# A change to a kernel

A Trainium2 kernel in raw Bass. Each change is traced through the code before it is run; then its result is given, and at the end why.

## The inputs

From the reference program:

~~~python
D_MODEL = 1024
BATCH = 1
SEQ = 512
DEPTH = 2
CHUNK = 64
LN_EPS = 1e-5
GMLP_HEADS = 4
GMLP_WIDTH = D_MODEL
GMLP_HEAD_DIM = GMLP_WIDTH // GMLP_HEADS
GMLP_BLOCK = 128
POOL_WINDOWS = (2, 4, 8, 16)
POOL_GROUPS = len(POOL_WINDOWS)
POOL_WIDTH = D_MODEL
POOL_GROUP_DIM = POOL_WIDTH // POOL_GROUPS
EVEN_IN = 3 * GMLP_WIDTH + 2 * POOL_WIDTH
EVEN_MIX = GMLP_WIDTH + POOL_WIDTH
MLA_HEADS = 16
MLA_NOPE = 128
MLA_ROPE = 64
MLA_V = 128
MLA_Q_RANK = 256
MLA_KV_RANK = 128
MLA_WIDTH = MLA_HEADS * MLA_V
ODD_IN = MLA_Q_RANK + MLA_KV_RANK + MLA_ROPE + MLA_WIDTH
ROPE_THETA = 10000.0
Q_BLOCK = 128
ATTN_SCALE = (MLA_NOPE + MLA_ROPE) ** -0.5
DEEPNORM_ALPHA = (2.0 * DEPTH) ** 0.25
DEEPNORM_BETA = (8.0 * DEPTH) ** -0.25
N_EVEN = (DEPTH + 1) // 2
N_ODD = DEPTH // 2
D_MIX = D_MODEL
D_RET = D_MIX // 2
D_SB = D_MIX - D_RET
RET_HEADS = 4
RET_HEAD_DIM = D_RET // RET_HEADS
SB_HEADS = 8
SB_HEAD_DIM = D_SB // SB_HEADS
ROPE_BASE = 10000.0
EPS = 1e-6
ADA_SCALE = 0.2
def setup_inputs(seed=0):
    out = dict(first_inputs(seed))
    for name, value in second_inputs(seed + 1).items():
        if name != "x":
            out[name + "_2"] = value
    return out
def setup_inputs(seed=0):
    import zlib
    import numpy as np
    out = dict(_drawn_inputs(seed))
    spreads = {}
    factors = {'ada_b': 8.0,
     'gmlp_norm_g': 8.0,
     'gmlp_norm_b': 8.0,
     'gmlp_bs': 8.0,
     'pool_b': 8.0,
     'pool_scale': 4.383,
     'mla_q_norm_g': 8.0,
     'mla_kv_norm_g': 8.0,
     'norm_g_2': 8.0,
     'b_ada_2': 3.576,
     'final_g_2': 2.809}
    for name, (base, spread) in spreads.items():
        noise = np.random.default_rng([zlib.crc32(name.encode()), seed]).standard_normal(out[name].shape)
        drawn = base * np.exp(spread * noise) if base else spread * noise
        out[name] = __import__('jax').numpy.asarray(drawn.astype(out[name].dtype))
    for name, factor in factors.items():
        out[name] = (out[name] * factor).astype(out[name].dtype)
    return out
~~~

## The kernel

This version passes the check below. Parts that the changes do not touch are left out, as marked.

~~~python
import itertools
from contextlib import ExitStack
import numpy as np
import concourse.bass as bass
from concourse import mybir
F32 = mybir.dt.float32
F32R = mybir.dt.float32r
I32 = mybir.dt.int32
ALU = mybir.AluOpType
ACT = mybir.ActivationFunctionType
AX = mybir.AxisListType
P = 128
D = 1024
S = 512
NB = S // P
DC = D // P
DEPTH = 4
HD = 256
GH = 4
WINDOWS = (2, 4, 8, 16)
PAD = 16
# ... lines 22 to 27 left out
TILE = 2048
HEAD_COLS = 1280
QUARTER = 512
SEC = 8
# ... lines 32 to 41 left out
COL = {}
# ... lines 43 to 46 left out
    COL[_name] = _n
    _n += _k
NCOL = _n
MAT = {}
_m = 0
for _name, _k in (("ident", P), ("ones", P), ("center", P), ("strict", P), ("edge", 4 * PAD)):
    MAT[_name] = _m
# ... lines 54 to 59 stand in the diff
PIECES_WITH = {}
_n = 2 * SEC
# ... lines 62 to 65 left out
def plan_steps():
    steps = []
    st = {"T": 0, "C": 0, "post": 0, "cast": 0, "val": 0, "m": 0, "stat": 0}
    tile_done = {}
# ... lines 70 to 79 stand in the diff
        st["C"] += 1
        d = dict(op="chunk", kind=kind, T=T, C=C, **kw)
        if tmp:
            d["m"] = st["m"]
            st["m"] += 1
        if val:
            d["val"] = st["val"]
            st["val"] += 1
        if cast:
            d["cast"] = st["cast"]
            st["cast"] += 1
        if post:
            st["post"] += 1
        d["post"] = st["post"] if post else None
        if tmp:
            tmp_owner[d["m"]] = st["post"]
        steps.append(d)
        if T is not None:
            tile_done[T] = ("chunk", C + 1)
        return d
    def stat(width, eps, mean, lhs, count_bank, banks, half=None, border=None):
# ... lines 101 to 103 left out
        steps.append(dict(op="stat_cols", **d))
        return d
    def redux(units, aside=False):
# ... lines 107 to 109 left out
    def after_tile(T):
        if T in REDUX_BEHIND:
            redux(REDUX_BEHIND[T])
    def border(l, last):
        ln, both = l < 3, l == 2
# ... lines 115 to 126 left out
        steps.append(dict(op="out_add", l=l - 1, last=last, half=0))
        at = 0
        for part in ("by_gain", "by_bias", "sq_gain", "sum2", "sum1") if both else ("sum2", "sum1"):
# ... lines 130 to 138 left out
        steps.append(dict(op="stat_bcast", **s))
# ... lines 140 to 156 left out
        left = dict(s=s["stat"], rho=both and rho["stat"])
        steps.append(dict(op="border_cols", l=l))
# ... lines 159 to 162 left out
        steps.append(dict(op="out_add", l=l - 1, last=last[-1:], half=1))
# ... lines 164 to 168 left out
        right = dict(s=s["stat"], rho=both and rho["stat"])
        if l < 4:
            steps.append(dict(op="fours", l=l, items=range(1, 2)))
        steps.append(dict(op="stat_bcast", **s))
        if both:
            steps.append(dict(op="fours", l=l, items=range(2, 3)))
            steps.append(dict(op="stat_bcast", **rho))
        if l < 4:
# ... lines 177 to 201 stand in the diff
            chunk("Y", None, g=g, e=e, n=2 * g + e)
    for g in range(4):
        T = begin()
        for sub in range(2):
            chunk("XB", T, n=2 * g + sub, g=g, sub=sub, tmp=False)
# ... lines 207 to 212 left out
    steps.append(dict(op="mixb_split", part=range(6)))
    steps.append(dict(op="out_early"))
    pool_mm(3)
    steps.append(dict(op="mixb_split", part=(6, 7), T=T))
# ... lines 217 to 222 left out
    T = begin()
# ... lines 224 to 227 left out
    T = T + 1
    steps.append(dict(op="qkv_squares"))
    after_tile(T)
    for i in range(8):
        T = begin()
        for sub in range(2):
# ... lines 234 to 254 left out
        steps.append(dict(op="head", h=h))
# ... lines 256 to 261 left out
        T = begin()
# ... lines 263 to 310 left out
        C = st["C"] + (l == 2)
        def out_part(*part):
            steps.append(dict(op="out_part", l=l, T=T, C=C, part=part))
        steps.append(dict(op="att_scores", l=l, u=7, g=base + 7))
        T = begin(late_ada=True, late_low=True)
        out_part(0, 1, 2, 3)
        steps.append(dict(op="stat_bcast", **norm))
        steps.append(dict(op="ret_norm", l=l, u=6, s=norm["stat"]))
        steps.append(dict(op="late_low", T=T, ada=False))
        steps.append(dict(op="mix_split", l=l, high=(6,), low=(6,)))
        steps.append(dict(op="att_mid", l=l, u=7, g=base + 7))
# ... lines 322 to 324 left out
        steps.append(dict(op="stat_bcast", **norm))
        steps.append(dict(op="ret_norm", l=l, u=7, s=norm["stat"]))
        out_part(6)
        steps.append(dict(op="mix_split", l=l, high=(7,), low=(7,)))
# ... lines 329 to 338 left out
def build(nc, wt, adat, colst, matst, rmatst, xt, pos, wst, bst, poolt, decayt, rot, out):
    steps, totals, tile_done, tmp_owner, redux_chunk, head_tile, spare_tiles = plan_steps()
    NT = totals["T"]
    wb, before_in, landed, last_tile = [], [], [], {}
    for T in range(NT):
# ... lines 344 to 350 stand in the diff
        def sem(name):
            return ctx.enter_context(nc.semaphore(name))
# ... lines 353 to 360 left out
        cols = place("cols", [P, NCOL], F32)
        mats = place("mats", [P, NMAT], F32)
        rmats = place("rmats", [P, 4, P], F32R)
        upper = rmats[:, 3, :]
        mod = place("mod", [P, 8 * UNITS], F32)
        red = place("red", [P, 2, 32], F32)
        cond = place("cond", [P, 16], F32)
# ... lines 368 to 370 left out
        h_scale = place("h_scale", [P, DEPTH, DC], F32)
        h_shift = place("h_shift", [P, DEPTH, DC], F32)
# ... lines 373 to 400 left out
        w_raw = [place(f"w_raw{i}", [P, TILE], F32) for i in range(2)]
        w_hi = [place(f"w_hi{i}", [P, TILE], F32R) for i in range(2)]
        w_lo = [place(f"w_lo{i}", [P, TILE], F32R) for i in range(2)]
        ada_raw = place("ada_raw", [P, 2, D], F32)
        acc = place("acc", [P, 2, D], F32)
# ... lines 406 to 417 left out
        ada_first = place("ada_first", [P, 16, D], F32, area)
# ... lines 419 to 498 left out
        bank = ctx.enter_context(nc.psum_tensor("bank", [P, 8, S], F32))
        ident = mats[:, MAT["ident"]:MAT["ident"] + P]
        ones = mats[:, MAT["ones"]:MAT["ones"] + P]
# ... lines 502 to 504 left out
        def col(name, i=0, n=1):
            return cols[:, COL[name] + i:COL[name] + i + n]
        def f(t):
            return t.bitcast(F32)
        cols_in = sem("cols_in")
        const_in = sem("const_in")
        x_landed = [sem(f"x_landed{i}") for i in range(4)]
        rmats_in = sem("rmats_in")
        layer0_in = sem("layer0_in")
        pool_in = sem("pool_in")
# ... lines 515 to 525 stand in the diff
        quarter_done = sem("quarter_done")
# ... lines 527 to 534 left out
        cast_done = sem("cast_done")
# ... lines 536 to 542 stand in the diff
        h_lo_done = sem("h_lo_done")
# ... lines 544 to 631 left out
        SCORE_PLACE = [(1, 0), (1, P), (2, 0), (3, 0)]
        TURN_PLACE = [(4, 0), (4, P), (0, 0), (4, 0)]
        RET_PLACE = [(0, 0), (1, 0), (2, 0), (1, 384)]
# ... lines 635 to 648 left out
        def wait_unit_out(eng, g):
            if g >= 0:
                l, u = g // 8, g % 8
                if u < SP_PAIRS:
                    eng.wait_ge(ao_full, SP_PAIRS * l + u + 1)
# ... lines 654 to 660 stand in the diff
                piece_at[SEC * units[0] + i] = units, i
# ... lines 662 to 667 stand in the diff
            kind, n = tile_done[T]
            eng.wait_ge(chunk_full if kind == "chunk" else pv_full, n)
# ... lines 670 to 685 left out
        def scores_at(i):
            bk, c0 = SCORE_PLACE[i]
# ... lines 688 to 690 left out
        def split_with(T):
            if T in spare_tiles:
                return []
            if T + 1 in spare_tiles:
                return [T + 2]
            tiles = [T + 1] if T + 1 < NT else []
            return tiles + [T + 2] if T + 2 in spare_tiles else tiles
# ... lines 698 to 715 left out
            return 2 * l + half + 1 if l < 2 else 4 * l - 2 + 2 * half
# ... lines 717 to 723 stand in the diff
        BORDER_FOUR = dict(zip((1, 2, 3), FOURS.values()))
        OUT0_FIRST = next(d for d in kinds if d["kind"] == "OUT0")
        OUT1_FIRST = next(d for d in kinds if d["kind"] == "OUT1")
        OUT1_EARLY = 6
        FIRST_TURN = {d["l"]: d for d in kinds if d["kind"] == "VT" and d["u"] == 0}
# ... lines 729 to 734 left out
        LAST_IN_HALVES = [d for d in kinds if d.get("halves")]
        HALF_COUNT = {d["C"]: i + 1 for i, d in enumerate(LAST_IN_HALVES)}
        CHUNK_BANK, RIGHT_BANK, BEFORE_IN_BANK, last_in = {}, {}, {}, {}
        for d in kinds:
            aside = d["kind"] in ("AV", "AG") and d["u"] == 0 or d["kind"] == "QC" and d["n"] >= 2 or d.get("aside")
# ... lines 740 to 745 stand in the diff
                bk = 2
            elif d["kind"] == "AQ" and d["u"] == 1:
                bk = 7
            CHUNK_BANK[d["C"]] = bk
            if d.get("halves"):
# ... lines 751 to 757 left out
        def wait_taken(eng, C):
            if C < 0:
                return
            if direct[C]:
                eng.wait_ge(post_done, post_at[C])
            else:
                eng.wait_ge(chunk_taken, taken(C + 1))
            if C in SPLIT_POST:
                eng.wait_ge(post_done, SPLIT_POST[C])
        POST_VT_BEFORE = {}
        before = None
        post_of = {}
        for d in steps:
            if d["op"] == "chunk" and d["kind"] == "AV":
                POST_VT_BEFORE[d["C"]] = before
            if d["op"] == "chunk" and d["kind"] == "VT":
                before = d["post"]
            if d["op"] == "chunk":
                key = (d["kind"], d.get("l", 0), d.get("n", d.get("u", d.get("h"))), d.get("c", 0))
                post_of[key] = d["post"]
# ... lines 778 to 792 stand in the diff
                if before_in[T] >= 0:
                    sp.wait_ge(w_lo_done, before_in[T] + 1)
                if 2 <= before_in[T] - head_tile <= MH // 2:
                    sp.wait_ge(uv_lo_done, before_in[T] - head_tile - 1)
                if T == spare_tiles[0]:
                    sp.wait_ge(mixb_lo_done, DC)
                    sp.wait_ge(chunk_full, Y_CHUNK[3] + 1)
                elif T == spare_tiles[1]:
                    sp.wait_ge(pv_full, MH)
                elif T == spare_tiles[2]:
                    sp.wait_ge(ro_full, RH)
                n = cols_of[T]
                sp.dma_start(w_raw[wb[T]][:, 0:n], wt[T, :, 0:n]).then_inc(w_landed[wb[T]], 16)
            def pieces(T):
                for q in PIECES_WITH.get(T, ()):
                    if q >= 2 * SEC + 2:
                        sp.wait_ge(ada_done, pieces_summed(q - 1))
                    units, i = piece_at[q]
# ... lines 811 to 813 left out
                    for e, u in enumerate(units):
                        sp.dma_start(ada_raw[n * e:n * e + n, q % 2, :],
                                     adat[SEC * u + i // w, rows, :]).then_inc(ada_landed[q % 2], 16)
            for T in range(NT):
# ... lines 818 to 821 left out
                if T not in spare_tiles:
                    if T - 1 in spare_tiles:
# ... lines 824 to 830 stand in the diff
                if T == head_tile + MH // 2 + DC + 1:
                    wait_tile_done(sp, T - 2)
                    sp.dma_start(decay[:], decayt).then_inc(decay_in, 16)
                    sp.dma_start(rot_c[:], rot[0]).then_inc(decay_in, 16)
                    sp.dma_start(rot_s[:], rot[1]).then_inc(decay_in, 16)
            for half, tok in enumerate(HALVES):
                for n in range(DC):
                    sp.wait_ge(fin_done, DC * half + n + 1)
                    sp.dma_start(out[:, n, tok], outf[:, n, tok]).then_inc(out_done, 16)
            sp.wait_ge(out_done, 32 * DC)
        @block.tensor
        def _(pe):
            def mm3(dst, ah, al, bh, bl, start, stop):
# ... lines 844 to 866 stand in the diff
                            ins = mm3(dst[:, i * HD:(i + 1) * HD], h_hi[:, k, blk], h_lo[:, k, blk],
                                      w_hi[wb[T]][:, w], w_lo[wb[T]][:, w], i == 0 and k == 0, k == DC - 1)
                        if k == DC - 1:
                            ins.then_inc(chunk_full, 1)
            def fours(l, items):
# ... lines 872 to 876 left out
                if 0 in items:
                    pe.wait_ge(w_lo_done, four[-1]["T"] + 1)
# ... lines 879 to 883 left out
                for j in rounds:
                    k, tok = BLOCK[j]
                    pe.wait_ge(h_lo_done, H_BASE[l] + j + 1)
                    for d in order:
                        bk = CHUNK_BANK[d["C"]]
# ... lines 889 to 975 left out
            def out_part(d):
                T, C = d["T"], d["C"]
                for i in d["part"]:
                    k = MIX_ORDER[i]
                    if i == 0:
                        pe.wait_ge(w_lo_done, T + 1)
                        for c in range(2):
                            wait_taken(pe, BEFORE_IN_BANK[C + c])
# ... lines 984 to 990 left out
            def chunk(d, late=False, early=False):
                kind, T, C = d["kind"], d["T"], d["C"]
                between = kind == "AQ" and d["u"] == 1
                if C in IN_FOURS or d.get("halves"):
# ... lines 995 to 1003 stand in the diff
                    wait_taken(pe, before)
                dst = bank[:, CHUNK_BANK[C], :]
                if kind == "redux":
                    n = len(d["units"])
                    pe.wait_ge(quarter_done, 1)
                    pe.wait_ge(ada_done, pieces_summed(SEC * (d["units"][-1] + 1)))
# ... lines 1010 to 1042 left out
                else:
                    order = MIX_ORDER if kind in ("OUT2", "OUT3") else range(DC)
                    for i, k in enumerate(order):
# ... lines 1046 to 1050 left out
                        if kind not in ("OUT2", "OUT3"):
                            wait_h(layer[0], k)
# ... lines 1053 to 1055 left out
                        ins = mm3(dst, w_hi[wb[T]][:, a:a + P], w_lo[wb[T]][:, a:a + P],
                                  h_hi[:, k, :], h_lo[:, k, :], i == 0, i == DC - 1)
                if not early:
                    ins.then_inc(chunk_full, 1)
# ... lines 1060 to 1088 stand in the diff
                if j == 0:
# ... lines 1090 to 1129 left out
            def head_scores(t, i):
# ... lines 1131 to 1138 left out
                bk, c = scores_at(i)
# ... lines 1140 to 1144 left out
            def head_turn(t, i):
# ... lines 1146 to 1150 left out
                bk, c0 = TURN_PLACE[i]
# ... lines 1152 to 1185 left out
                                        skip_group_check=True)
                    ins.then_inc(z_full, 1)
# ... lines 1188 to 1194 stand in the diff
                    layer[0] = d["l"]
                    fours(d["l"], d["items"])
                elif op == "out_half":
                    out_half(d)
                elif op == "columns_of":
# ... lines 1200 to 1205 stand in the diff
                elif op == "spatial_rows":
                    pe.wait_ge(ws_done, 1)
                    pe.matmul(bank[:, 4, :], ones, ws[:].rearrange("p h t -> p (h t)"), start=True,
                              stop=True).then_inc(rows_full, 1)
                elif op == "spatial":
# ... lines 1211 to 1213 left out
                    pe.wait_ge(post_done, post_of["V", 0, h, 1])
# ... lines 1215 to 1228 left out
                elif op == "stat_cols":
# ... lines 1230 to 1241 left out
                    else:
# ... lines 1243 to 1249 left out
                        src = {"q2": kv_sq[:, 0, :], "kv2": kv_sq[:, 1, :], "ret2": ret_sq[:]}[lhs]
# ... lines 1251 to 1326 left out
                elif op == "att_mid":
# ... lines 1328 to 1338 left out
                    else:
# ... lines 1340 to 1344 left out
                        for J in range(NB):
                            bk, c0 = RET_PLACE[J]
# ... lines 1347 to 1366 left out
        def _(act):
            link = chain(act, "act")
            def split_tile(T):
                n = early_columns(T)
                act.wait_ge(w_landed[wb[T]], landed[T])
                j = T - head_tile
                if 2 <= j < MH // 2:
                    act.wait_ge(ql_full, 2 * (j - 1))
                elif j == MH // 2:
                    act.wait_ge(v_full, 2 * (j - 1))
# ... lines 1377 to 1382 stand in the diff
            def high(l, j):
# ... lines 1384 to 1386 left out
                act.activation(h_hi[:, k, tok], t, ACT.Identity, scale=h_scale[:, l, k:k + 1],
                               bias=h_shift[:, l, k:k + 1]).then_inc(h_hi_done, 1)
            def stream(k):
# ... lines 1390 to 1392 left out
                act.activation(x[:, k, :], x[:, k, :], ACT.Identity, scale=col("ln_g", k),
                               bias=col("ln_b", k)).then_inc(x_new, 1)
# ... lines 1395 to 1426 left out
            def split_heads(d):
                kind, src = d["kind"], bank[:, CHUNK_BANK[d["C"]], :]
# ... lines 1429 to 1441 left out
            def chunk(d):
# ... lines 1443 to 1455 left out
                if "m" in d:
                    if d["m"] >= 4:
                        act.wait_ge(post_done, tmp_owner[d["m"] - 4])
                    dst = tmp[:, d["m"] % 4, :]
                src = bank[:, CHUNK_BANK[C], :]
                func, scale, bias = ACT.Copy, 1.0, 0.0
                if kind == "redux":
# ... lines 1463 to 1465 left out
                    dst, src = red[:, g % 2, 0:n], src[:, 0:n]
                elif kind == "Z":
                    func = ACT.Silu
                elif kind == "ZB":
                    act.wait_ge(post_done, post_of["Z", 0, d["n"], 0])
                    func, dst = ACT.Silu, park[:, d["n"], :]
                elif kind == "XB":
# ... lines 1473 to 1476 left out
                    dst = padded[:, d["n"] % 2, PAD:PAD + S]
                elif kind == "Y":
                    func, bias = ACT.Identity, col("pool_b", d["n"])
                elif kind == "QC":
                    dst = qkv[:, d["n"], :]
                elif kind == "SZ":
                    func, dst = ACT.Silu, sz[:, d["n"], :]
                elif kind == "AV":
                    if d["g"] >= 1:
                        act.wait_ge(post_done, POST_VT_BEFORE[d["C"]])
                    dst = v_raw[:]
                elif kind == "AG":
# ... lines 1489 to 1491 left out
                    func, dst = ACT.Silu, ag[:, g % 2, :]
# ... lines 1493 to 1499 stand in the diff
            v_count = 0
# ... lines 1501 to 1508 stand in the diff
                        v_count += 1
                        act.wait_ge(v_var_done, v_count)
                        act.activation(v_sd[:], v_mv[:, :, 1], ACT.Sqrt, bias=col("eps", 0)).then_inc(v_sd_done, 1)
                elif op == "stat_cols":
                    c = columns(d)
                    act.wait_ge(stv_done, d["stat"] + 1)
                    act.activation(st_sd[:, c], st_var[:, c], ACT.Sqrt,
# ... lines 1516 to 1526 stand in the diff
                    act.wait_ge(sums_done, l + 1)
                    for c in d["last"]:
# ... lines 1529 to 1532 left out
                        dst = sqr if c["n"] == DC - 1 else sum1
                        act.activation(dst[:, tok], x[:, c["n"], tok], ACT.Square).then_inc(last_sq, 1)
                elif op == "blocks":
                    blocks(d["l"], d["part"])
                elif op == "mixb_split" and "T" in d:
                    for n in d["part"]:
                        act.wait_ge(post_done, post_of["Y", 0, n, 0])
                        act.activation(mixb_hi[:, n, :], park[:, n, :], ACT.Copy).then_inc(mixb_hi_done, 1)
# ... lines 1541 to 1557 left out
                elif op == "head":
                    t = d["h"]
                    here, ahead, before = 0 <= t < MH, t + 1 < MH, 0 <= t - 1 < MH
                    def exp(i):
                        g = NB * t + i
                        bk, c = scores_at(i)
# ... lines 1564 to 1570 left out
                    def copy_turned(i):
                        g = NB * (t - 1) + i
                        bk, c0 = TURN_PLACE[i]
# ... lines 1574 to 1674 left out
        def _(dve):
            link = chain(dve, "dve")
            def split_tile(T):
                n = early_columns(T)
                dve.wait_ge(w_hi_done, T + 1)
                dve.tensor_tensor(w_lo[wb[T]][:, 0:n], w_raw[wb[T]][:, 0:n], f(w_hi[wb[T]][:, 0:n]),
                                  ALU.subtract).then_inc(w_lo_done, 1)
            def split_late(T, c):
# ... lines 1683 to 1702 stand in the diff
                if k == 0:
                    if g >= 2:
                        dve.wait_ge(cond_spread, 16 + 4)
# ... lines 1706 to 1718 stand in the diff
                                             ALU.add).then_inc(ada_done, 1)
            def ada_pieces(T):
                for q in PIECES_WITH.get(T, ()):
                    ada_piece(q)
            def rope(src, ct, sn, turned, res, half, signal):
# ... lines 1724 to 1729 left out
                dve.tensor_tensor(res, res, turned, ALU.add).then_inc(signal, 1)
# ... lines 1731 to 1742 left out
            def chunk(d):
# ... lines 1744 to 1941 left out
            def h_low(k):
                dve.wait_ge(h_hi_done, k + 1)
                dve.wait_ge(h_v_done, k + 1)
                dve.tensor_tensor(h_lo[:, k, :], tmp[:, 2 + k % 2, :], f(h_hi[:, k, :]),
                                  ALU.subtract).then_inc(h_lo_done, 1)
            def h_columns(l):
# ... lines 1948 to 1950 left out
                link(dve.tensor_scalar(h_scale[:, l, :], scale, 1.0, None, ALU.add))
                if l == 1:
                    link(dve.tensor_tensor(h_shift[:, 1, :], h_scale[:, 1, :], col("ln_b", 0, 8), ALU.mult))
                    link(dve.tensor_tensor(h_shift[:, 1, :], h_shift[:, 1, :], shift, ALU.add))
# ... lines 1955 to 1968 stand in the diff
                    return bank[:, 7, NB * i + c.start:NB * i + c.stop]
# ... lines 1970 to 2086 left out
            dve.tensor_scalar(eps_ln[:], col("eps", 0), 1.0 / ALPHA ** 2, None, ALU.mult)
            for src, dst, w in ((cond[:], cond_four, 4), (cond[:, 8:16], cond_pair, 2)):
                n = P // w
# ... lines 2090 to 2103 stand in the diff
                        ada_pieces(T)
                elif op == "chunk":
                    if d["kind"] == "XB" and d["n"] == 0:
                        dve.wait_ge(sv_full, 2 * GH)
                        dve.wait_ge(sv_taken, 2 * GH)
# ... lines 2109 to 2136 left out
                elif op == "mixb_split":
                    for n in d["part"]:
                        dve.wait_ge(mixb_hi_done, n + 1)
                        dve.tensor_tensor(mixb_lo[:, n, :], park[:, n, :], f(mixb_hi[:, n, :]),
# ... lines 2141 to 2150 stand in the diff
                                      ALU.add).then_inc(quarter_done, 1)
                elif op == "out_add":
# ... lines 2153 to 2304 left out
        def _(pool):
# ... lines 2306 to 2327 left out
            for d in steps:
# ... lines 2329 to 2365 left out
                elif op == "mixb_split":
                    pool.wait_ge(chunk_full, XB_LAST + 1)
                    for n in () if "T" in d else d["part"]:
# ... lines 2369 to 2377 stand in the diff
                                           h_shift[:, 0, k:k + 1], ALU.mult, ALU.add).then_inc(h_v_done, 1)
                elif op == "blocks":
                    l = d["l"]
                    if d["part"] == 0:
                        pool.wait_ge(cols_done, l)
                    for j in (range(0, 3), range(3, HALF_BLOCKS), range(HALF_BLOCKS, ITEMS))[d["part"]]:
# ... lines 2384 to 2388 left out
                        pool.tensor_scalar(tmp[:, 2 + j % 2, tok], t, h_scale[:, l, k:k + 1],
                                           h_shift[:, l, k:k + 1], ALU.mult, ALU.add).then_inc(h_v_done, 1)
# ... lines 2391 to 2466 left out
    wt = np.stack(tiles)
    ada = np.concatenate([A(ada_w), A(w_ada_2)]).reshape(DEPTH, DC, P, 3, D).transpose(0, 3, 1, 2, 4)
    ada = np.ascontiguousarray(ada.reshape(DEPTH * 3 * DC, P, D))
    def col(v):
        return A(v).reshape(-1, P).T
# ... lines 2472 to 2516 left out
~~~

## The check

Each version is built for the chip and then run in the instruction-level simulator with its race detector on. The run must end, and the outputs must be finite and agree with the reference within bounds. A version can fail by a data race, a semaphore race, a deadlock, NaN or inf, wrong values, a read of memory that it has not written, or a refusal by the build. The simulator fills memory that was never written with NaN and refuses most reads of bytes that still belong to an earlier tile.

## Change 1, to the kernel above

~~~diff
--- before.py
+++ after.py
@@ -54,6 +54,9 @@
     _m += _k
 NMAT = _m
 DIRECT_PIECES = (1, 3)
+FIRST_BLOCKS = 5
+X_PARTS = ((0, 2), (2, 4), (4, 5), (5, 8))
+X_PART_OF = {k: i for i, (a, b) in enumerate(X_PARTS) for k in range(a, b)}
 GROUPS = ((0,), (1,), (2, 3, 4, 5), (6, 7, 8, 9), (10, 11))
 GROUP_OF = {u: g for g, units in enumerate(GROUPS) for u in units}
 REDUX_BEHIND = {17: GROUPS[2]}
@@ -70,10 +73,10 @@
     tmp_owner = {}
     redux_chunk = {}
     spare_tiles = []
-    def begin(late_ada=False, late_low=False):
+    def begin(late_ada=False, late_low=False, split=True):
         T = st["T"]
         st["T"] += 1
-        steps.append(dict(op="tile", T=T, late_ada=late_ada, late_low=late_low))
+        steps.append(dict(op="tile", T=T, late_ada=late_ada, late_low=late_low, split=split))
         return T
     def chunk(kind, T, tmp=True, post=True, cast=False, val=False, **kw):
         C = st["C"]
@@ -177,25 +180,39 @@
             steps.append(dict(op="fours", l=l, items=range(3 if both else 2, ITEMS)))
         blocks(2)
         steps[-1].update(right)
+    def head_pair(h, T):
+        return [chunk("V", T, h=h, c=c) for c in range(2)]
+    def split_ahead(T):
+        steps.append(dict(op="split_ahead", T=T))
+    def spatial(h):
+        steps.append(dict(op="spatial", h=h))
     steps.append(dict(op="first_mods"))
-    steps.append(dict(op="h", l=0))
-    for h in range(GH):
-        T = begin()
-        chunk("V", T, h=h, c=0)
-        chunk("V", T, h=h, c=1)
-        if h == 0:
-            steps.append(dict(op="spatial_rows"))
-        else:
-            steps.append(dict(op="spatial", h=h - 1))
-        after_tile(T)
+    steps.append(dict(op="h", l=0, part=0))
+    steps.append(dict(op="first_blocks"))
+    steps.append(dict(op="h", l=0, part=1))
+    both = [begin(split=False), begin()]
+    head_pair(0, both[0])
+    split_ahead(3)
+    steps.append(dict(op="spatial_rows"))
+    head_pair(1, both[1])
+    T = begin(split=False)
+    chunk("V", T, h=2, c=0)
+    split_ahead(4)
+    chunk("V", T, h=2, c=1)
+    spatial(0)
+    after_tile(T)
+    T = begin(split=False)
+    head_pair(3, T)
+    spatial(1)
+    after_tile(T)
     for kind in ("U", "Z", "ZB"):
         for i in range(4):
             T = begin()
             for sub in range(2):
                 d = chunk(kind, T, n=2 * i + sub, sub=sub, tmp=kind != "ZB", post=kind != "ZB",
                           cast=kind == "Z", val=kind == "Z")
-            if kind == "U" and i == 0:
-                steps.insert(len(steps) - 1, dict(op="spatial", h=GH - 1))
+                if kind == "U" and (i, sub) in ((0, 1), (1, 0)):
+                    spatial(2 + i)
             after_tile(T)
     def pool_mm(g):
         for e in range(2):
@@ -344,7 +361,7 @@
         kind = 2 + spare_tiles.index(T) if T in spare_tiles else sum(t not in spare_tiles for t in range(T)) % 2
         wb.append(kind)
         before_in.append(last_tile.get(kind, -1))
-        landed.append(16 + (landed[before_in[T]] if kind in last_tile else 0))
+        landed.append(16 + (landed[before_in[T]] if kind in last_tile else 16 if T < 2 else 0))
         last_tile[kind] = T
     cols_of = {T: HEAD_COLS if head_tile <= T < head_tile + MH // 2 else TILE for T in range(NT)}
     with ExitStack() as ctx:
@@ -515,11 +532,14 @@
         decay_in = sem("decay_in")
         w_landed = [sem(f"w_landed{i}") for i in range(5)]
         w_hi_done = sem("w_hi_done")
+        first_hi = sem("first_hi")
+        first_lo = sem("first_lo")
+        first_sum = sem("first_sum")
         w_lo_done = sem("w_lo_done")
         uv_hi_done = sem("uv_hi_done")
         uv_lo_done = sem("uv_lo_done")
         ada_landed = [sem(f"ada_landed{i}") for i in range(2)]
-        ada_first_landed = [sem(f"ada_first_landed{i}") for i in range(16)]
+        ada_first_landed = [sem(f"ada_first_landed{i}") for i in range(SEC)]
         ada_done = sem("ada_done")
         cond_done = sem("cond_done")
         cond_spread = sem("cond_spread")
@@ -536,7 +556,6 @@
         cols_done = sem("cols_done")
         first_full = sem("first_full")
         first_cols = sem("first_cols")
-        ada_half = sem("ada_half")
         h_t = sem("h_t")
         h_hi_done = sem("h_hi_done")
         h_v_done = sem("h_v_done")
@@ -654,7 +673,7 @@
                 else:
                     eng.wait_ge(ro_full, RH * l + u - SP_PAIRS + 1)
         def pieces_summed(q):
-            return q - sum(i < q for i in DIRECT_PIECES)
+            return q - 2 * SEC
         piece_at = {}
         for units in GROUPS:
             for i in range(SEC * len(units)):
@@ -662,6 +681,13 @@
         ada_in = {}
         for q in range(2 * SEC, SEC * UNITS):
             ada_in[q] = 16 * len(piece_at[q][0]) + ada_in.get(q - 2, 0)
+        FIRST_COLS = (slice(0, FIRST_BLOCKS * P), slice(FIRST_BLOCKS * P, D))
+        FIRST_WEIGHTS = (slice(0, FIRST_BLOCKS * HD), slice(FIRST_BLOCKS * HD, TILE))
+        FIRST_K = (range(FIRST_BLOCKS), range(FIRST_BLOCKS, DC))
+        FIRST_ORDER = [(part, u, k) for part in range(2) for u in range(2) for k in range(SEC)
+                       if part or u or k not in DIRECT_PIECES]
+        def first_summed(part, u):
+            return sum((p, v) <= (part, u) for p, v, k in FIRST_ORDER)
         def wait_tile_done(eng, T):
             if T < 0:
                 return
@@ -717,7 +743,8 @@
         kinds = [d for d in steps if d["op"] == "chunk"]
         Y_CHUNK = {d["g"]: d["C"] for d in kinds if d["kind"] == "Y" and d["e"] == 1}
         AG_CHUNK = {d["g"]: d["C"] for d in kinds if d["kind"] == "AG"}
-        PAIRED = {d["C"] for d in kinds if (d["kind"], d.get("h"), d.get("c")) == ("V", 0, 0)}
+        PAIRED = [d for d in kinds if d["kind"] == "V" and d["h"] < 2 and d["c"] == 0]
+        IN_PAIRS = {d["C"] + c for d in PAIRED for c in range(2)}
         FOURS = {d["C"]: kinds[i:i + 4] for i, d in enumerate(kinds) if (d["kind"], d.get("n", d.get("u"))) in
                  (("QC", 0), ("AQ", 0))}
         IN_FOURS = {C + i for C in FOURS for i in range(4)}
@@ -740,6 +767,8 @@
             bk = d["C"] % 2
             if aside:
                 bk = 6 if aside == 6 else 2 + d.get("sub", 0)
+            elif d["kind"] == "V":
+                bk = 2 * (d["h"] % 2) + d["c"]
             elif d["kind"] == "SZ":
                 bk = 1 - d["sub"]
             elif d is OUT0_FIRST or d is OUT3_SECOND:
@@ -778,15 +807,32 @@
         @block.sync
         def _(sp):
             sp.dma_start(cols[:], colst).then_inc(cols_in, 16)
-            sp.dma_start(w_raw[0][:], wt[0]).then_inc(w_landed[0], 16)
-            for i in range(2 * SEC):
-                sp.dma_start(ada_first[:, i, :], adat[i]).then_inc(ada_first_landed[i], 16)
+            def weights(T, part):
+                c = FIRST_WEIGHTS[part]
+                sp.dma_start(w_raw[T][:, c], wt[T, :, c]).then_inc(w_landed[T], 16)
+            def ada_pair(i, part):
+                c = FIRST_COLS[part]
+                sp.dma_start(ada_first[:, 2 * i:2 * i + 2, c],
+                             adat[2 * i:2 * i + 2, :, c].rearrange("i p d -> p i d")).then_inc(ada_first_landed[i], 16)
+            def features(i):
+                k = slice(*X_PARTS[i])
+                sp.dma_start(x[:, k, :], xt[:, k, :]).then_inc(x_landed[i], 16)
+            weights(0, 0)
+            for i in range(SEC):
+                ada_pair(i, 0)
                 if i == 0:
                     sp.dma_start(mats[:], matst).then_inc(const_in, 16)
                     sp.dma_start(rmats_raw[:], rmatst).then_inc(rmats_in, 16)
-            for i in range(4):
-                sp.dma_start(x[:, 2 * i:2 * i + 2, :], xt[:, 2 * i:2 * i + 2, :]).then_inc(x_landed[i], 16)
-            sp.dma_start(w_raw[1][:], wt[1]).then_inc(w_landed[1], 16)
+            for i in range(3):
+                features(i)
+            weights(1, 0)
+            for i in range(SEC // 2):
+                ada_pair(i, 1)
+            weights(0, 1)
+            features(3)
+            for i in range(SEC // 2, SEC):
+                ada_pair(i, 1)
+            weights(1, 1)
             sp.dma_start(ws[:], wst).then_inc(layer0_in, 16)
             sp.dma_start(bs[:], bst).then_inc(layer0_in, 16)
             def load(T):
@@ -824,7 +870,8 @@
                         pieces(T - 2)
                     pieces(T - 1)
                 if T == 4:
-                    sp.wait_ge(ada_done, pieces_summed(2 * SEC))
+                    sp.wait_ge(first_sum, len(FIRST_ORDER))
+                    sp.wait_ge(first_full, 4)
                     sp.dma_start(poolw[:], poolt).then_inc(pool_in, 16)
                 if T == spare_tiles[0]:
                     sp.dma_start(posi[:], pos.partition_broadcast(P)).then_inc(layer0_in, 16)
@@ -844,23 +891,21 @@
                 pe.matmul(dst, ah, bl, start=start, stop=False, skip_group_check=True)
                 pe.matmul(dst, al, bh, start=False, stop=False, skip_group_check=True)
                 return pe.matmul(dst, ah, bh, start=False, stop=stop, skip_group_check=True)
-            def keep_busy(n):
+            def keep_busy(n, bk):
                 for i in range(n):
-                    pe.matmul(bank[:, 3, :], upper, rmats[:].rearrange("p a b -> p (a b)"), start=True, stop=True)
+                    pe.matmul(bank[:, bk, :], upper, rmats[:].rearrange("p a b -> p (a b)"), start=True, stop=True)
             h_seen = [0]
             def wait_h(l, k):
                 if 8 * l + k + 1 > h_seen[0]:
                     h_seen[0] = 8 * l + k + 1
                     pe.wait_ge(h_lo_done, h_seen[0])
             layer = [0]
-            def chunk_pair(d):
+            def chunk_pair(d, ks):
                 T, C = d["T"], d["C"]
-                for c in range(2):
-                    wait_taken(pe, BEFORE_IN_BANK[C + c])
-                for k in range(DC):
-                    wait_h(layer[0], k)
+                for k in ks:
+                    wait_h(0, k)
                     for c in range(2):
-                        dst = bank[:, (C + c) % 2, :]
+                        dst = bank[:, CHUNK_BANK[C + c], :]
                         for i in range(2):
                             blk = slice((2 * c + i) * P, (2 * c + i + 1) * P)
                             w = slice(k * HD, (k + 1) * HD)
@@ -995,9 +1040,11 @@
                     return
                 if kind == "VT" and d["u"] == 0 and not late:
                     return
-                if C in PAIRED:
-                    return chunk_pair(d)
-                if C - 1 in PAIRED or kind in ("OUT2", "OUT3") and d["n"] < 2:
+                if C == PAIRED[0]["C"]:
+                    for pair in PAIRED:
+                        pe.wait_ge(w_lo_done, pair["T"] + 1)
+                        chunk_pair(pair, FIRST_K[1])
+                if C in IN_PAIRS or kind in ("OUT2", "OUT3") and d["n"] < 2:
                     return
                 before = BEFORE_IN_BANK[C]
                 if before >= 0:
@@ -1060,29 +1107,36 @@
             def first_mods():
                 pe.wait_ge(cond_done, 1)
                 for i in DIRECT_PIECES:
-                    pe.wait_ge(ada_first_landed[i], 16)
-                    for j in range(DC):
+                    pe.wait_ge(ada_first_landed[i // 2], 16)
+                    for j in FIRST_K[0]:
                         pe.matmul(bank[:, 6, j:j + 1], ada_first[:, i, j * P:(j + 1) * P], cond[:, i:i + 1],
                                   start=i == DIRECT_PIECES[0] and j == 0, stop=False, skip_group_check=True)
                 pe.wait_ge(const_in, 16)
-                pe.wait_ge(ada_done, pieces_summed(SEC))
-                for j in range(DC):
+                pe.wait_ge(first_sum, first_summed(0, 0))
+                for j in FIRST_K[0]:
                     ins = pe.matmul(bank[:, 6, j:j + 1], acc[:, 0, j * P:(j + 1) * P], ones[:, 0:1],
                                     start=False, stop=True, skip_group_check=True)
                 ins.then_inc(first_full, 1)
                 pe.wait_ge(masks_done, 1)
                 pe.wait_ge(upper_done, 1)
-                keep_busy(22)
-                for half, bk in ((0, 7), (1, 4)):
-                    if half == 0:
-                        pe.wait_ge(ada_half, 1)
-                    else:
-                        pe.wait_ge(ada_done, pieces_summed(2 * SEC))
-                    for j in range(4 * half, 4 * half + 4):
-                        ins = pe.matmul(bank[:, bk, j:j + 1], acc[:, 1, j * P:(j + 1) * P], ones[:, 0:1],
-                                        start=True, stop=True)
-                    ins.then_inc(first_full, 1)
-                keep_busy(4)
+                keep_busy(9, 3)
+                first_sums(0, 1, 7)
+                keep_busy(4, 3)
+            def first_sums(part, u, bk):
+                pe.wait_ge(first_sum, first_summed(part, u))
+                for j in FIRST_K[part]:
+                    ins = pe.matmul(bank[:, bk, j:j + 1], acc[:, u, j * P:(j + 1) * P], ones[:, 0:1],
+                                    start=True, stop=True)
+                ins.then_inc(first_full, 1)
+            def first_blocks():
+                pe.wait_ge(first_lo, 1)
+                chunk_pair(PAIRED[0], FIRST_K[0])
+                pe.wait_ge(first_lo, 2)
+                chunk_pair(PAIRED[1], FIRST_K[0][:-1])
+                first_sums(1, 0, 6)
+                chunk_pair(PAIRED[1], FIRST_K[0][-1:])
+                first_sums(1, 1, 7)
+                keep_busy(8, 5)
             def head_qr(j):
                 T = head_tile + j
                 pe.wait_ge(w_lo_done, T + 1)
@@ -1188,7 +1242,8 @@
             for d in steps:
                 op = d["op"]
                 if op == "tile":
-                    pe.wait_ge(w_lo_done, d["T"] + 1)
+                    if d["T"] >= 2:
+                        pe.wait_ge(w_lo_done, d["T"] + 1)
                 elif op == "chunk":
                     chunk(d)
                 elif op == "fours":
@@ -1200,6 +1255,8 @@
                     columns_of(d)
                 elif op == "first_mods":
                     first_mods()
+                elif op == "first_blocks":
+                    first_blocks()
                 elif op == "gain_sums":
                     pe.wait_ge(gain_part_done, 1)
                     pe.matmul(bank[:, 7, 0:3], ones, gain_part[:], start=True, stop=True).then_inc(gain_full, 1)
@@ -1377,6 +1434,10 @@
                 else:
                     wait_tile_done(act, before_in[T])
                 act.activation(w_hi[wb[T]][:, 0:n], w_raw[wb[T]][:, 0:n], ACT.Copy).then_inc(w_hi_done, 1)
+            def split_first(T, part, signal):
+                c = FIRST_WEIGHTS[part]
+                act.wait_ge(w_landed[T], 16 * (part + 1))
+                act.activation(w_hi[T][:, c], w_raw[T][:, c], ACT.Copy).then_inc(signal, 1)
             def split_late(T, c):
                 act.wait_ge(v_full, 2 * (T - head_tile - 1))
                 act.activation(w_hi[wb[T]][:, c], w_raw[wb[T]][:, c], ACT.Copy).then_inc(uv_hi_done, 1)
@@ -1493,7 +1554,7 @@
                 act.activation(dst, src, func, scale=scale, bias=bias).then_inc(chunk_taken, 1)
             act.wait_ge(cols_in, 16)
             act.activation(cond[:], col("c", 0, 16), ACT.Silu).then_inc(cond_done, 1)
-            split_tile(0)
+            split_first(0, 0, first_hi)
             act.wait_ge(rmats_in, 16)
             act.activation(rmats[:, 0:3, :].rearrange("p a b -> p (a b)"), rmats_raw[:, 0:3 * P],
                            ACT.Copy).then_inc(masks_done, 1)
@@ -1501,8 +1562,13 @@
             for d in steps:
                 op = d["op"]
                 if op == "tile":
-                    for T in split_with(d["T"]):
+                    for T in split_with(d["T"]) if d["split"] else ():
                         split_tile(T)
+                elif op == "split_ahead":
+                    split_tile(d["T"])
+                elif op == "first_blocks":
+                    split_first(1, 0, first_hi)
+                    split_first(0, 1, w_hi_done)
                 elif op == "chunk":
                     chunk(d)
                     if d["kind"] == "V":
@@ -1516,11 +1582,13 @@
                                    bias=eps_ln[:] if d["mean"] else eps_rho[:] if d["lhs"] == "derived" else
                                    col("eps", d["eps"])).then_inc(sts_done, 1)
                 elif op == "h" and d["l"] == 0:
-                    for k in range(DC):
-                        act.wait_ge(first_cols, k // 4 + 1)
-                        act.wait_ge(x_landed[k // 2], 16)
+                    for k in FIRST_K[d["part"]]:
+                        act.wait_ge(first_cols, d["part"] + 1)
+                        act.wait_ge(x_landed[X_PART_OF[k]], 16)
                         act.activation(h_hi[:, k, :], x[:, k, :], ACT.Identity, scale=h_scale[:, 0, k:k + 1],
                                        bias=h_shift[:, 0, k:k + 1]).then_inc(h_hi_done, 1)
+                    if d["part"] == 1:
+                        split_first(1, 1, w_hi_done)
                 elif op == "out_add":
                     l, half = d["l"], d["half"]
                     tok = HALVES[half]
@@ -1683,20 +1751,27 @@
                 dve.wait_ge(uv_hi_done, T - head_tile - 1)
                 dve.tensor_tensor(w_lo[wb[T]][:, c], w_raw[wb[T]][:, c], f(w_hi[wb[T]][:, c]),
                                   ALU.subtract).then_inc(uv_lo_done, 1)
+            def split_first(T, part, ready, signal):
+                c = FIRST_WEIGHTS[part]
+                dve.wait_ge(ready, T + 1)
+                dve.tensor_tensor(w_lo[T][:, c], w_raw[T][:, c], f(w_hi[T][:, c]), ALU.subtract).then_inc(signal, 1)
+            def first_piece(i):
+                part, u, k = FIRST_ORDER[i]
+                c = FIRST_COLS[part]
+                dve.wait_ge(ada_first_landed[(SEC * u + k) // 2], 16 * (part + 1))
+                src, w = ada_first[:, SEC * u + k, c], cond[:, k:k + 1]
+                if k == 0:
+                    dve.tensor_scalar(acc[:, u, c], src, w, None, ALU.mult).then_inc(first_sum, 1)
+                else:
+                    dve.wait_ge(first_sum, i)
+                    dve.scalar_tensor_tensor(acc[:, u, c], src, w, acc[:, u, c], ALU.mult,
+                                             ALU.add).then_inc(first_sum, 1)
             def ada_piece(q):
-                if q in DIRECT_PIECES:
-                    return
                 units, k = piece_at[q]
                 u, g = units[0], GROUP_OF[units[0]]
-                if q < 2 * SEC:
-                    dve.wait_ge(ada_first_landed[q], 16)
-                    src = ada_first[:, q, :]
-                else:
-                    dve.wait_ge(ada_landed[q % 2], ada_in[q])
-                    src = ada_raw[:, q % 2, :]
-                if len(units) == 1:
-                    c = cond[:, k:k + 1]
-                elif len(units) == 2:
+                dve.wait_ge(ada_landed[q % 2], ada_in[q])
+                src = ada_raw[:, q % 2, :]
+                if len(units) == 2:
                     c = cond_pair[:, k // 2, k % 2:k % 2 + 1]
                 else:
                     c = cond_four[:, 8 * (u // 6) + k // 4, k % 4:k % 4 + 1]
@@ -1706,13 +1781,8 @@
                     if g >= 4:
                         dve.wait_ge(chunk_full, redux_chunk[g - 2] + 1)
                     elif g >= 2:
-                        dve.wait_ge(first_full, 1 if g == 2 else 3)
+                        dve.wait_ge(first_full, 3 if g == 2 else 4)
                     dve.tensor_scalar(acc[:, g % 2, :], src, c, None, ALU.mult).then_inc(ada_done, 1)
-                elif q == 2 * SEC - 1:
-                    dve.wait_ge(ada_done, pieces_summed(q))
-                    for half, signal in ((slice(0, QUARTER), ada_half), (slice(QUARTER, D), ada_done)):
-                        dve.scalar_tensor_tensor(acc[:, 1, half], src[:, half], c, acc[:, 1, half], ALU.mult,
-                                                 ALU.add).then_inc(signal, 1)
                 else:
                     dve.wait_ge(ada_done, pieces_summed(q))
                     dve.scalar_tensor_tensor(acc[:, g % 2, :], src, c, acc[:, g % 2, :], ALU.mult,
@@ -1955,14 +2025,14 @@
                 else:
                     link(dve.tensor_copy(h_shift[:, l, :], shift))
                 dve.tensor_tensor(h_scale[:, l, :], h_scale[:, l, :], gain, ALU.mult).then_inc(cols_done, 1)
-            def first_columns():
-                dve.wait_ge(first_full, 1)
-                dve.tensor_tensor(h_shift[:, 0, :], bank[:, 6, 0:DC], col("ada_b", 0, DC), ALU.add)
-                for half, bk in ((0, 7), (1, 4)):
-                    j = slice(4 * half, 4 * half + 4)
-                    dve.wait_ge(first_full, 2 + half)
-                    dve.scalar_tensor_tensor(h_scale[:, 0, j], bank[:, bk, j], 1.0, col("ada_b", DC + 4 * half, 4),
-                                             ALU.add, ALU.add).then_inc(first_cols, 1)
+            def first_columns(part):
+                j = slice(FIRST_K[part][0], FIRST_K[part][-1] + 1)
+                scale_b = slice(COL["ada_b"] + DC + j.start, COL["ada_b"] + DC + j.stop)
+                dve.wait_ge(first_full, 2 * part + 1)
+                dve.tensor_tensor(h_shift[:, 0, j], bank[:, 6, j], col("ada_b", j.start, j.stop - j.start), ALU.add)
+                dve.wait_ge(first_full, 2 * part + 2)
+                dve.scalar_tensor_tensor(h_scale[:, 0, j], bank[:, 7, j], 1.0, cols[:, scale_b],
+                                         ALU.add, ALU.add).then_inc(first_cols, 1)
             def statistics(d):
                 si, w, c = d["stat"], 1.0 / d["width"], columns(d)
                 def held(i):
@@ -2090,14 +2160,15 @@
                 for e in range(w):
                     for i in range(w):
                         dve.tensor_copy(dst[n * e:n * e + n, :, i], src[n * i:n * i + n, :]).then_inc(cond_spread, 1)
-            split_tile(0)
-            for q in range(2 * SEC):
-                ada_piece(q)
+            split_first(0, 0, first_hi, first_lo)
+            left, right = first_summed(0, 1), first_summed(1, 0)
+            for i in range(left):
+                first_piece(i)
             for d in steps:
                 op = d["op"]
                 if op == "tile":
                     T = d["T"]
-                    if not d["late_low"]:
+                    if d["split"] and not d["late_low"]:
                         for t in split_with(T):
                             split_tile(t)
                     if not d["late_ada"]:
@@ -2141,10 +2212,26 @@
                                           ALU.subtract).then_inc(mixb_lo_done, 1)
                     if "T" in d:
                         ada_pieces(d["T"])
-                elif op == "h" and d["l"] == 0:
-                    first_columns()
-                    for k in range(DC):
+                elif op == "split_ahead":
+                    split_tile(d["T"])
+                elif op == "h" and d["part"] == 0:
+                    first_columns(0)
+                    for k in FIRST_K[0]:
                         h_low(k)
+                        if 1 <= k < FIRST_BLOCKS - 1:
+                            first_piece(left + k - 1)
+                elif op == "first_blocks":
+                    split_first(1, 0, first_hi, first_lo)
+                    for i in range(left + FIRST_BLOCKS - 2, right):
+                        first_piece(i)
+                    split_first(0, 1, w_hi_done, w_lo_done)
+                    for i in range(right, len(FIRST_ORDER)):
+                        first_piece(i)
+                    first_columns(1)
+                elif op == "h" and d["part"] == 1:
+                    for k in FIRST_K[1]:
+                        h_low(k)
+                    split_first(1, 1, w_hi_done, w_lo_done)
                     dve.wait_ge(layer0_in, 32)
                     dve.memset(ws[64:P, :, 0:64], 0.0).then_inc(ws_done, 1)
                     dve.tensor_reduce(quarter[:], ident.rearrange("p (e r) -> p e r", e=4), AX.X,
@@ -2369,9 +2456,9 @@
                         pool.wait_ge(post_done, post_of["Y", 0, n, 0])
                         cast(mixb_hi[:, n, :], park[:, n, :]).then_inc(mixb_hi_done, 1)
                 elif op == "h" and d["l"] == 0:
-                    for k in range(DC):
-                        pool.wait_ge(first_cols, k // 4 + 1)
-                        pool.wait_ge(x_landed[k // 2], 16)
+                    for k in FIRST_K[d["part"]]:
+                        pool.wait_ge(first_cols, d["part"] + 1)
+                        pool.wait_ge(x_landed[X_PART_OF[k]], 16)
                         if k >= 2:
                             pool.wait_ge(h_lo_done, k - 1)
                         pool.tensor_scalar(tmp[:, 2 + k % 2, :], x[:, k, :], h_scale[:, 0, k:k + 1],
~~~

### Trace

1. The hunks, in diff order:
   - Constants: `FIRST_BLOCKS = 5`, `X_PARTS`, `X_PART_OF`.
   - `begin` gains `split`. The plan is reordered to first_mods, h part 0, first_blocks, h part 1, tiles 0 and 1, V0, split_ahead(3), rows, V1, tile 2 and so on. `spatial` moves one head later.
   - `landed` starts at 32 for T < 2.
   - New semaphores `first_hi`, `first_lo`, `first_sum`. `ada_first_landed` shrinks from 16 to 8, and `ada_half` goes.
   - `pieces_summed` is rebased. `FIRST_COLS`, `FIRST_WEIGHTS`, `FIRST_K`, `FIRST_ORDER` are added. V banks become `2 * (h % 2) + c`.
   - SP: wt[0], wt[1] and the ada pieces load in two parts each. The poolw wait changes.
   - PE: `chunk_pair` over ks, `first_sums` in banks 6 and 7, keep_busy in banks 3 and 5.
   - ACT, DVE, Pool: `split_first`, `first_piece`, `first_columns(part)`, h in two parts.

2. `FIRST_ORDER` counts. Part 0, u 0 skips k 1 and 3, leaving 6 entries; u 1 adds 8, making 14. Part 1 adds 8 and 8, making 22 and 30. So `first_summed` gives 6, 14, 22, 30, with left = 14 and right = 22. DVE runs 0–13 before the loop, 14–16 beside k = 1, 2, 3, then 17–21, then 22–29. None is skipped or doubled. Each `acc` update waits `first_sum >= i`, or starts its own column range at k == 0. Part 0 writes columns 0:640 and part 1 writes 640:1024. The direct pieces are multiplied on PE for j 0–4 only, and part 1 includes k 1 and 3. The arithmetic is complete.

3. Can the startup chain deadlock? PE needs first_sum 6 and 14 (before the DVE loop), then gives first_full 1 and 2. DVE gives first_cols 1; ACT and Pool make h 0–4; DVE makes h_lo 1–5. Pool at k waits `h_lo_done >= k - 1`, which an earlier trip supplies. `first_lo` 2 needs `first_hi` 2, which ACT gives right after h part 0. DVE's `split_first(0, 1, ...)` needs w_hi_done 1, ACT's next instruction. PE gives first_full 3 at sum 22 and 4 at sum 30, DVE gives first_cols 2, and h 5–7 follow. ACT's `split_first(1, 1, w_hi_done)` makes w_hi_done 2, DVE makes w_lo_done 2, and PE's second half of pair 1 proceeds. No cycle appears.

4. Weight columns: `FIRST_WEIGHTS[0]` is 0:1280, and k = 4 ends at 5·256 = 1280, so first_lo covers every block in `FIRST_K[0]`. Start occurs at k == 0 and chunk_full at k == 7; two pairs give 4 increments. `C in IN_PAIRS` returns for C = 0 to 3.

5. PSUM. Does PE rewrite bank 6 or 7 under the DVE reader? `first_columns(0)` reads columns 0–4 of bank 6 after first_full 1 and of bank 7 after first_full 2, ahead on DVE of piece 21. PE returns to bank 6 only after first_sum 22, and to bank 7 only after 30. It has also passed h_lo_done, which depends on that DVE read. New writes touch columns 5–7; `start` clears bits, not data. The V1 accumulation opens bank 3 at k 0 after keep_busy on the same engine, and the later dummy uses bank 5. The shown accesses are ordered. The spatial matmuls' banks are on lines left out.

6. Tiles after the first. Tile 1 splits 2, split_ahead gives 3 and 4, and tile 4 splits 5, so each is split once. For `split_tile(3)` ACT waits tile 1 done, chunk_full 4, which PE raises without needing V0 or V1 taken. The load of tile 2 waits w_lo_done 1; landed[2] is 16 + 32 = 48. The counts agree.

7. Ada groups: `pieces_summed(q)` is q − 16. Piece 18 waits ada_done 1, raised by piece 16; group 2 totals 32 at q = 48. `acc` slot 0 is reused after first_full 3 and slot 1 after 4. The poolw load waits all 30 sums and first_full 4, covering DVE and the direct PE reads of `ada_first`. Other overlays of that area are on left-out lines.

8. h inputs: k 0,1 use x_landed 0; 2,3 use 1; 4 uses 2; 5–7 use 3, matching `X_PARTS`. Spatial(0) now follows V2; V2's banks 0 and 1 need only V0 taken by ACT, so the shown waits allow it.

9. DMA semaphores. `ada_pair(i, 0)` and `ada_pair(i, 1)` both do `.then_inc(ada_first_landed[i], 16)`. SP issues both without any wait on the first. DVE waits `16 * (part + 1)`, so 16 for part 0, and PE also waits 16. Is 16 proof that part 0 landed? Each transfer contributes up to sixteen separate engine completions. The Trainium skill's page on DMA says that with two DMAs in flight on one semaphore, a wait for the earlier total can be met by early completions of the later one, and asks for one semaphore per in-flight slot. It also states that completion is not FIFO per issuing engine, so SP's queue order does not close the question.

10. The same form occurs at `weights(0, 0)` and `weights(0, 1)` on `w_landed[0]`: ACT's `split_first(0, 0, first_hi)` waits 16 while the second transfer can already be adding. `w_landed[1]` repeats it. Does any consumer gate the second issue? Between them SP runs only `dma_start` calls, so no. The waits for 32 are sound, being the whole total then issued; the waits for 16 are not.

11. Contrast with the passing code: ada_first had sixteen semaphores, one per transfer, x had four, and a second load into w_raw came only after w_lo_done. `layer0_in` is waited at 32, the total of both loads then issued. The diff therefore creates the first printed intermediate waits on a shared DMA semaphore. This does not show how strictly the detector treats one queue, so some chance of passing remains.

12. Weighing: counts, banks and the startup chain close on the printed lines. The open fault is the wait for 16 on `w_landed[0]` and `ada_first_landed[i]`, which increments of two unordered transfers can meet. It stands at the first ACT split and the first DVE pieces. The forecast is a semaphore race reported there.

Verdict before the run: it fails with a semaphore race (chance of passing: 36 in 100).

### Result

The version failed with a semaphore race.

~~~text
SemaphoreRace: SP (I-209) increments semaphore 124:ada_first_landed0 from 16 to 32 and is not ordered after DVE (I-10255)'s wait for it >= 16, which can be met by SP (I-195) (incremented it to 16) and also by this update: on hardware the wait may pass after either.
~~~

## Trying a fix

Steps 9 and 10 found it: SP (I-195) and SP (I-209) are the two parts of pair 0 on `ada_first_landed0`, and DVE (I-10255) waits for 16. Each part needs its own semaphore, in `w_landed[0]` and `w_landed[1]` too; the start of `landed` returns to 16.

~~~diff
--- before.py
+++ after.py
@@ -362,5 +362,5 @@
         wb.append(kind)
         before_in.append(last_tile.get(kind, -1))
-        landed.append(16 + (landed[before_in[T]] if kind in last_tile else 16 if T < 2 else 0))
+        landed.append(16 + (landed[before_in[T]] if kind in last_tile else 0))
         last_tile[kind] = T
     cols_of = {T: HEAD_COLS if head_tile <= T < head_tile + MH // 2 else TILE for T in range(NT)}
@@ -532,4 +532,5 @@
         decay_in = sem("decay_in")
         w_landed = [sem(f"w_landed{i}") for i in range(5)]
+        w_first_landed = [sem(f"w_first_landed{i}") for i in range(2)]
         w_hi_done = sem("w_hi_done")
         first_hi = sem("first_hi")
@@ -540,5 +541,5 @@
         uv_lo_done = sem("uv_lo_done")
         ada_landed = [sem(f"ada_landed{i}") for i in range(2)]
-        ada_first_landed = [sem(f"ada_first_landed{i}") for i in range(SEC)]
+        ada_first_landed = [[sem(f"ada_first_landed{part}_{i}") for i in range(SEC)] for part in range(2)]
         ada_done = sem("ada_done")
         cond_done = sem("cond_done")
@@ -810,9 +811,9 @@
             def weights(T, part):
                 c = FIRST_WEIGHTS[part]
-                sp.dma_start(w_raw[T][:, c], wt[T, :, c]).then_inc(w_landed[T], 16)
+                sp.dma_start(w_raw[T][:, c], wt[T, :, c]).then_inc((w_landed if part else w_first_landed)[T], 16)
             def ada_pair(i, part):
                 c = FIRST_COLS[part]
                 sp.dma_start(ada_first[:, 2 * i:2 * i + 2, c],
-                             adat[2 * i:2 * i + 2, :, c].rearrange("i p d -> p i d")).then_inc(ada_first_landed[i], 16)
+                             adat[2 * i:2 * i + 2, :, c].rearrange("i p d -> p i d")).then_inc(ada_first_landed[part][i], 16)
             def features(i):
                 k = slice(*X_PARTS[i])
@@ -1108,5 +1109,5 @@
                 pe.wait_ge(cond_done, 1)
                 for i in DIRECT_PIECES:
-                    pe.wait_ge(ada_first_landed[i // 2], 16)
+                    pe.wait_ge(ada_first_landed[0][i // 2], 16)
                     for j in FIRST_K[0]:
                         pe.matmul(bank[:, 6, j:j + 1], ada_first[:, i, j * P:(j + 1) * P], cond[:, i:i + 1],
@@ -1437,5 +1438,5 @@
             def split_first(T, part, signal):
                 c = FIRST_WEIGHTS[part]
-                act.wait_ge(w_landed[T], 16 * (part + 1))
+                act.wait_ge((w_landed if part else w_first_landed)[T], 16)
                 act.activation(w_hi[T][:, c], w_raw[T][:, c], ACT.Copy).then_inc(signal, 1)
             def split_late(T, c):
@@ -1759,5 +1760,5 @@
                 part, u, k = FIRST_ORDER[i]
                 c = FIRST_COLS[part]
-                dve.wait_ge(ada_first_landed[(SEC * u + k) // 2], 16 * (part + 1))
+                dve.wait_ge(ada_first_landed[part][(SEC * u + k) // 2], 16)
                 src, w = ada_first[:, SEC * u + k, c], cond[:, k:k + 1]
                 if k == 0:
~~~

Every first-part and second-part transfer now has a semaphore of its own until its wait has passed. The load of tile 2 raises `w_landed[0]` from 16 to 32 only after `w_lo_done` 1, hence after ACT's wait for 16. The patch adds ten semaphores, which should fit. The remaining risk is a second fault behind this one, above all in the left-out overlays of `ada_first` and the spatial banks; passing is more likely than not. Chance of passing: 77 in 100.

The patched version passed the check.

The pass confirms that a semaphore for each part removes the race, and the patch cures the fault: each wait for 16 now counts one transfer. It adds no wait and keeps all split loads in their order, giving up only ten more semaphores. The `w_landed` hunks were not run apart from the others, so the pass does not prove them needed. The patched version was not run on a chip.

## Why change 1 failed

An increment that a wait did not count is safe if it is ordered after that wait, or after the increments that the wait counted; here it was ordered after neither. The message applies this rule, and the Trainium skill's DMA page gives the hardware side: early engine completions of a later transfer can fill an earlier one's count. Before the change each of the sixteen pieces had its own semaphore, and reloads of a weight buffer were gated by `w_lo_done`. On a chip the failing version could read columns not yet landed.

The trace in hindsight. Step 9 decided it, and the message names exactly its pair of transfers. The result settles step 11's doubt: sharing one issuing queue did not make the checker accept the intermediate wait. Step 10's `w_landed` fault is not named by the message; the patched version mends it with `w_first_landed` for part 0. Steps 5 and 7 left the spatial banks and the overlays of the `ada_first` area to lines left out; the patched version passed with both unchanged.

To carry over. When two DMAs share a semaphore and a consumer waits for the first one's total, check whether anything orders the second's increments after that wait, or after the first's own increments; if not, give each DMA its own semaphore, issue the second only after one of the two, or let the consumer wait for the total of both.
